# Expert-weighting stage (`weigh`): PSUM divided between the dense partial products and running sums for the gathered token blocks

A Trainium2 kernel in raw Bass, reviewed for correctness before it was run.

## The reference

~~~python
import math
import jax, jax.numpy as jnp
from jax import lax
import numpy as np
D_MODEL = 1024
BATCH = 1
SEQ = 1024
DEPTH = 1
CHUNK = 64
Q_BLOCK = 128
HEAD_DIM = 64
DA_HEADS = 4
DA_VDIM = 2 * HEAD_DIM
DA_QK_WIDTH = DA_HEADS * 2 * HEAD_DIM
DA_WIDTH = DA_HEADS * DA_VDIM
SB_HEADS = 8
SB_WIDTH = SB_HEADS * HEAD_DIM
MIX_WIDTH = DA_WIDTH + SB_WIDTH
IN_WIDTH = 2 * DA_QK_WIDTH + DA_WIDTH + 3 * SB_WIDTH
ROPE_THETA = 500000.0
ROPE_DIM = HEAD_DIM // 4
PEER_HEADS = 8
PEER_QDIM = 256
PEER_HALF = PEER_QDIM // 2
N_KEYS = 128
N_EXPERTS = N_KEYS * N_KEYS
PEER_TOPK = 16
PEER_TOKEN_BLOCK = 128
EPS = 1e-6
kernel_name = "hybrid_diffattn_stickbreaking_peer"
def rmsnorm(x, g):
    xf = x.astype(jnp.float32)
    return xf * lax.rsqrt(jnp.mean(xf * xf, axis=-1, keepdims=True) + EPS) * g.astype(jnp.float32)
def rope_tables(seq):
    pos = jnp.arange(seq, dtype=jnp.float32)
    inv_freq = 1.0 / (ROPE_THETA ** (jnp.arange(0, ROPE_DIM, 2, dtype=jnp.float32) / ROPE_DIM))
    ang = pos[:, None] * inv_freq[None, :]
    return jnp.cos(ang), jnp.sin(ang)
def partial_rope(t, cos, sin):
    half = ROPE_DIM // 2
    t1 = t[..., :half]
    t2 = t[..., half:ROPE_DIM]
    return jnp.concatenate([t1 * cos - t2 * sin, t2 * cos + t1 * sin, t[..., ROPE_DIM:]], axis=-1)
def diff_attention(q, k, v, lam, sub_g, lambda_init):
    seq = q.shape[3]
    scale = HEAD_DIM ** -0.5
    outs = []
    for i in range(seq // Q_BLOCK):
        q0 = i * Q_BLOCK
        kend = q0 + Q_BLOCK
        s = jnp.einsum('bhcqd,bhckd->bhcqk', q[:, :, :, q0:kend], k[:, :, :, :kend]) * scale
        qpos = jnp.arange(q0, kend)
        kpos = jnp.arange(kend)
        mask = (kpos[None, :] // CHUNK) <= (qpos[:, None] // CHUNK)
        p = jax.nn.softmax(jnp.where(mask, s, -jnp.inf), axis=-1)
        w = p[:, :, 0] - lam * p[:, :, 1]
        outs.append(jnp.einsum('bhqk,bhkd->bhqd', w, v[:, :, :kend]))
    o = jnp.concatenate(outs, axis=2)
    return rmsnorm(o, sub_g) * (1.0 - lambda_init)
def stick_breaking_attention(q, k, v):
    seq = q.shape[2]
    scale = HEAD_DIM ** -0.5
    outs = []
    for i in range(seq // Q_BLOCK):
        q0 = i * Q_BLOCK
        kend = q0 + Q_BLOCK
        z = jnp.einsum('bhqd,bhkd->bhqk', q[:, :, q0:kend], k[:, :, :kend]) * scale
        qpos = jnp.arange(q0, kend)
        kpos = jnp.arange(kend)
        mask = kpos[None, :] < qpos[:, None]
        log_keep = jnp.where(mask, jax.nn.log_sigmoid(-z), 0.0)
        suffix = lax.cumsum(log_keep, axis=z.ndim - 1, reverse=True)
        log_a = jax.nn.log_sigmoid(z) + (suffix - log_keep)
        a = jnp.where(mask, jnp.exp(log_a), 0.0)
        outs.append(jnp.einsum('bhqk,bhkd->bhqd', a, v[:, :, :kend]))
    return jnp.concatenate(outs, axis=2)
def peer(xn, wq, keys, u, v):
    b, s, d = xn.shape
    t = b * s
    xt = xn.reshape(t, d)
    q = (xt @ wq.astype(jnp.float32)).reshape(t, PEER_HEADS, 2, PEER_HALF)
    sc = jnp.einsum('thcd,hcnd->thcn', q, keys.astype(jnp.float32))
    v1, i1 = lax.top_k(sc[:, :, 0], PEER_TOPK)
    v2, i2 = lax.top_k(sc[:, :, 1], PEER_TOPK)
    cand = (v1[..., :, None] + v2[..., None, :]).reshape(t, PEER_HEADS, PEER_TOPK * PEER_TOPK)
    best, ci = lax.top_k(cand, PEER_TOPK)
    e = (jnp.take_along_axis(i1, ci // PEER_TOPK, axis=-1) * N_KEYS
         + jnp.take_along_axis(i2, ci % PEER_TOPK, axis=-1))
    g = jax.nn.softmax(best, axis=-1)
    nb = t // PEER_TOKEN_BLOCK
    xb = xt.reshape(nb, PEER_TOKEN_BLOCK, d)
    eb = e.reshape(nb, PEER_TOKEN_BLOCK, PEER_HEADS * PEER_TOPK)
    gb = g.reshape(nb, PEER_TOKEN_BLOCK, PEER_HEADS * PEER_TOPK)
    def block(args):
        xx, ee, gg = args
        hid = jnp.einsum('td,tkd->tk', xx, u[ee].astype(jnp.float32))
        act = jax.nn.gelu(hid, approximate=False) * gg
        return jnp.einsum('tk,tkd->td', act, v[ee].astype(jnp.float32))
    out = lax.map(block, (xb, eb, gb))
    return out.reshape(b, s, d)
def setup_inputs(seed: int = 0) -> dict:
    key = jax.random.key(seed)
    ks = jax.random.split(key, 12)
    f32 = jnp.float32
    nrm = lambda k, shp, sc: jax.random.normal(k, shp, f32) * sc
    return {
        "x": nrm(ks[0], (BATCH, SEQ, D_MODEL), 1.0),
        "norm1_g": 1.0 + nrm(ks[1], (DEPTH, D_MODEL), 0.02),
        "w_in": nrm(ks[2], (DEPTH, D_MODEL, IN_WIDTH), D_MODEL ** -0.5),
        "da_qk_norm_g": 1.0 + nrm(ks[3], (DEPTH, 2, HEAD_DIM), 0.02),
        "da_lambda": nrm(ks[4], (DEPTH, 4, HEAD_DIM), 0.1),
        "da_subln_g": 1.0 + nrm(ks[5], (DEPTH, DA_VDIM), 0.02),
        "w_out": nrm(ks[6], (DEPTH, MIX_WIDTH, D_MODEL), MIX_WIDTH ** -0.5),
        "norm2_g": 1.0 + nrm(ks[7], (DEPTH, D_MODEL), 0.02),
        "peer_wq": nrm(ks[8], (DEPTH, D_MODEL, PEER_HEADS * PEER_QDIM), D_MODEL ** -0.5),
        "peer_keys": nrm(ks[9], (DEPTH, PEER_HEADS, 2, N_KEYS, PEER_HALF), PEER_HALF ** -0.5),
        "peer_u": nrm(ks[10], (DEPTH, N_EXPERTS, D_MODEL), D_MODEL ** -0.5),
        "peer_v": nrm(ks[11], (DEPTH, N_EXPERTS, D_MODEL), PEER_HEADS ** -0.5),
    }
def reference(x, norm1_g, w_in, da_qk_norm_g, da_lambda, da_subln_g, w_out, norm2_g,
              peer_wq, peer_keys, peer_u, peer_v):
    b, s, _ = x.shape
    cos, sin = rope_tables(s)
    splits = [DA_QK_WIDTH, 2 * DA_QK_WIDTH, 2 * DA_QK_WIDTH + DA_WIDTH,
              2 * DA_QK_WIDTH + DA_WIDTH + SB_WIDTH, 2 * DA_QK_WIDTH + DA_WIDTH + 2 * SB_WIDTH]
    h_res = x.astype(jnp.float32)
    for l in range(DEPTH):
        lambda_init = 0.8 - 0.6 * math.exp(-0.3 * l)
        hn = rmsnorm(h_res, norm1_g[l])
        proj = hn @ w_in[l].astype(jnp.float32)
        qa, ka, va, qb, kb, vb = jnp.split(proj, splits, axis=-1)
        qa = qa.reshape(b, s, DA_HEADS, 2, HEAD_DIM).transpose(0, 2, 3, 1, 4)
        ka = ka.reshape(b, s, DA_HEADS, 2, HEAD_DIM).transpose(0, 2, 3, 1, 4)
        va = va.reshape(b, s, DA_HEADS, DA_VDIM).transpose(0, 2, 1, 3)
        qa = partial_rope(rmsnorm(qa, da_qk_norm_g[l, 0]), cos, sin)
        ka = partial_rope(rmsnorm(ka, da_qk_norm_g[l, 1]), cos, sin)
        lp = da_lambda[l].astype(jnp.float32)
        lam = jnp.exp(jnp.sum(lp[0] * lp[1])) - jnp.exp(jnp.sum(lp[2] * lp[3])) + lambda_init
        oa = diff_attention(qa, ka, va, lam, da_subln_g[l], lambda_init)
        qb = qb.reshape(b, s, SB_HEADS, HEAD_DIM).transpose(0, 2, 1, 3)
        kb = kb.reshape(b, s, SB_HEADS, HEAD_DIM).transpose(0, 2, 1, 3)
        vb = vb.reshape(b, s, SB_HEADS, HEAD_DIM).transpose(0, 2, 1, 3)
        ob = stick_breaking_attention(qb, kb, vb)
        mix = jnp.concatenate([oa.transpose(0, 2, 1, 3).reshape(b, s, DA_WIDTH),
                               ob.transpose(0, 2, 1, 3).reshape(b, s, SB_WIDTH)], axis=-1)
        h_res = h_res + mix @ w_out[l].astype(jnp.float32)
        h_res = h_res + peer(rmsnorm(h_res, norm2_g[l]), peer_wq[l], peer_keys[l], peer_u[l], peer_v[l])
    return h_res.astype(x.dtype)
_drawn_inputs = setup_inputs
def setup_inputs(seed=0):
    import zlib
    import numpy as np
    out = dict(_drawn_inputs(seed))
    spreads = {}
    factors = {'da_lambda': 126.824, 'da_subln_g': 2.898, 'norm2_g': 4.259}
    for name, (base, spread) in spreads.items():
        noise = np.random.default_rng([zlib.crc32(name.encode()), seed]).standard_normal(out[name].shape)
        drawn = base * np.exp(spread * noise) if base else spread * noise
        out[name] = __import__('jax').numpy.asarray(drawn.astype(out[name].dtype))
    for name, factor in factors.items():
        out[name] = (out[name] * factor).astype(out[name].dtype)
    return out
~~~

## The kernel before

This version passed the check below.

Parts that the change does not touch are left out, as marked.

~~~python
import concourse.bass as bass
from concourse import mybir
from contextlib import ExitStack
F = mybir.dt.float32
R = mybir.dt.float32r
U32 = mybir.dt.uint32
ACT = mybir.ActivationFunctionType
ALU = mybir.AluOpType
AX = mybir.AxisListType
P = 128
T = 1024
D = 1024
C = D // P
TB = T // P
HALF = 512
PEER_HEADS = 8
K = 16
NK = 128
PICKS = PEER_HEADS * K
GB = 2
TD = T - GB * P
LOW = -3.0e38
EPS = 1e-6
def project(nc, a_hi, a_lo, ident, cos_d, sin_d, x_d, norm_g_d, w_d, qk_g_d, qT_d, kT_d, v_d):
    G = 6
    ITEMS = 8
    HD = 64
    NH = HALF // HD
    ROT = HD // 4 // 2
    with ExitStack() as c:
        def sb(name, shape, dt=F):
            return c.enter_context(nc.sbuf_tensor(name, shape, dt))
        def sem(name):
            return c.enter_context(nc.semaphore(name))
# ... lines 35 to 51 left out
        tr_ps = c.enter_context(nc.psum_tensor("tr_ps", [P, 2, C, P], F))
        pr_ps = c.enter_context(nc.psum_tensor("pr_ps", [P, 4, HALF], F))
# ... lines 54 to 66 left out
        pr_ok = sem("pr_ok")
        copied = sem("copied")
        sq_ok = sem("qk_sq_ok")
        qss_ok = sem("qss_ok")
# ... lines 71 to 150 left out
        def _(act):
# ... lines 152 to 176 left out
            for g in range(G):
                for k in range(ITEMS):
                    n = ITEMS * g + k
                    if g < 2:
                        act.wait_ge(pr_ok, n + 1)
                        act.activation(qk[:, g, k], pr_ps[:, n % 4], ACT.Copy)
                        if n >= 2:
                            act.wait_ge(qss_ok, n - 1)
                        act.activation(sq[:, n % 2], pr_ps[:, n % 4], ACT.Square).then_inc(copied, 1)
                    else:
                        slot = out_slot(stored)
# ... lines 188 to 202 left out
        def _(dve):
# ... lines 204 to 224 left out
            for g in range(2):
                for k in range(ITEMS):
                    n = ITEMS * g + k
                    dve.wait_ge(copied, n + 1)
                    dve.tensor_reduce(qk_ss[:, g, k], sq[:, n % 2].rearrange("p (h d) -> p h d", d=HD), AX.X,
                                      ALU.add).then_inc(qss_ok, 1)
# ... lines 231 to 258 left out
        def _(pe):
# ... lines 260 to 266 left out
            def item(g, k):
                n = ITEMS * g + k
                if 4 <= n < 4 + 2 * ITEMS:
                    pe.wait_ge(copied, n - 3)
                if n >= 4 + 2 * ITEMS:
                    pe.wait_ge(st_ok, stores_until(n - 4))
# ... lines 273 to 301 left out
STORED_BEFORE = {1: 0, 2: 16}
def route(nc, a_hi, a_lo, x_first, ident, x_d, w_out_d, norm_g_d, wq_d, keysT_d, h_d, score_d):
    G = 6
    ITEMS = 8
    KEYS = 2 * PEER_HEADS
    with ExitStack() as c:
        def sb(name, shape, dt=F):
            return c.enter_context(nc.sbuf_tensor(name, shape, dt))
        def sem(name):
            return c.enter_context(nc.semaphore(name))
# ... lines 312 to 323 left out
        tr_ps = c.enter_context(nc.psum_tensor("tr_ps3", [P, C, P], F))
        pr_ps = c.enter_context(nc.psum_tensor("pr_ps3", [P, 4, HALF], F))
        sc_ps = c.enter_context(nc.psum_tensor("sc_ps", [P, 2, 4, NK], F))
# ... lines 327 to 350 left out
        SCORED = 4 * ITEMS
# ... lines 352 to 546 left out
def hidden(nc, x_hi, x_lo, x_first, iota, iota16, ident, uT_d, u_d, score_d, hid_d, gate_d, pick_v, pick_act,
           blocks=TB):
    H = PEER_HEADS
    SLOTS = 16
    TOK = P // SLOTS
    BATCH = TOK // 2
    STAGE = 64
    PER = STAGE // TOK
    PARTS = 4
    RANKS = 13
    LOOKS = 8
    W = TD // 2
    NO_GATES = GB * SLOTS
    LAG = (SLOTS // 2, SLOTS)
    with ExitStack() as c:
        def sb(name, shape, dt=F):
            return c.enter_context(nc.sbuf_tensor(name, shape, dt))
        def sem(name):
            return c.enter_context(nc.semaphore(name))
# ... lines 566 to 587 left out
        tick = sb("tick", [P, 1])
        pick_u = sb("pick_u", [P, GB, PICKS], U32)
        pick_share = sb("pick_share", [P, GB, PICKS])
        found = sb("found", [P, GB, D])
        hid_ps = c.enter_context(nc.psum_tensor("hid_ps", [P, 2, 2, HALF], F))
        gate_ps = c.enter_context(nc.psum_tensor("gate_ps", [P, TOK, NK], F))
        turn_ps = c.enter_context(nc.psum_tensor("turn_ps", [P, 4, P], F))
# ... lines 595 to 623 left out
        def _(sp):
            def load_u(j):
                sp.dma_start(u_raw[:, :, :], uT_d[bass.ds(j, 1)].rearrange("o p c i -> p (o c) i"))\
                    .then_inc(u_in, 16)
            def load_scores(tb):
                sp.dma_start(score[:, :, :],
                             score_d[bass.ds(tb, 1)].rearrange("o t (h n) -> t (o h) n", n=NK))\
                    .then_inc(score_in, 16)
            def store_gates(tb, s, n):
                cols = slice(n * NK // PARTS, (n + 1) * NK // PARTS)
                sp.wait_ge(gate_ok, (tb - GB) * SLOTS + s + PER)
                sp.dma_start(gate_d[bass.ds(2 * (tb - GB) + s // PER, 1), :, cols].rearrange("o i j t -> i (o j) t"),
                             stage[:, s // PER, cols]).then_inc(stage_out[s // PER], 16)
            def body(tb, phase, ahead, last):
                for s in range(SLOTS):
# ... lines 639 to 651 left out
                    sp.wait_ge(hid_ok, j + 1)
                    sp.dma_start(hid_d[bass.ds(j, 1)].rearrange("o i t -> i (o t)"),
                                 hid[:, s % 2]).then_inc(hid_out[s % 2], 16)
                    if s % PER < PARTS and s >= PER and phase >= GB:
# ... lines 656 to 674 left out
        def _(act):
# ... lines 676 to 711 left out
            for g in range(GB):
                act.wait_ge(dotted[g], PICKS - LAG[g])
                act.wait_ge(late_dotted[g], LAG[g])
            act.activation(pick_act[:, :, :], pick_act[:, :, :], ACT.Gelu).then_inc(pick_gelu, 1)
        @block.gpsimd
        def _(pool):
# ... lines 718 to 721 left out
            def gather(g, n):
                if n:
                    pool.wait_ge(dotted[g], n)
                else:
                    pool.wait_ge(kept, g + 1)
                pool.indirect_dma_start(found[:, g], None, u_d,
                                        bass.IndirectOffsetOnAxis(ap=pick_u[:, g, n:n + 1], axis=0))\
                    .then_inc(found_in[g], 16)
            def gather_late(g, n):
                if n:
                    pool.wait_ge(late_dotted[g], n)
                else:
                    pool.wait_ge(looked, LOOKS * blocks)
                k = PICKS - LAG[g] + n
                pool.indirect_dma_start(late(g), None, u_d,
                                        bass.IndirectOffsetOnAxis(ap=pick_u[:, g, k:k + 1], axis=0))\
                    .then_inc(late_in[g], 16)
            def body(tb, phase, last):
# ... lines 740 to 753 left out
        def _(dve):
# ... lines 755 to 864 left out
            TABLES = 2
# ... lines 866 to 917 left out
            def dot(g, n):
                dve.wait_ge(found_in[g], 16 * (n + 1))
                dve.scalar_tensor_tensor(out=found[:, g], in0=found[:, g], scalar=1.0, in1=x_first[:, g],
                                         op0=ALU.mult, op1=ALU.mult,
                                         accum_out=pick_act[:, g, bass.ds(n, 1)]).then_inc(dotted[g], 1)
            def dot_late(g, n):
                k = PICKS - LAG[g] + n
                dve.wait_ge(late_in[g], 16 * (n + 1))
                dve.scalar_tensor_tensor(out=late(g), in0=late(g), scalar=1.0, in1=x_first[:, g],
                                         op0=ALU.mult, op1=ALU.mult,
                                         accum_out=pick_act[:, g, k:k + 1]).then_inc(late_dotted[g], 1)
            def body(tb, phase, last):
                for s in range(SLOTS):
# ... lines 931 to 957 left out
            for g in range(GB):
                dot(g, PICKS - LAG[g] - 1)
            for g, n in late_picks(SLOTS - 1):
                dot_late(g, n)
            dve.wait_ge(pick_gelu, 1)
            dve.tensor_tensor(pick_act[:, :, :], pick_act[:, :, :], pick_share[:, :, :], ALU.mult)
        @block.tensor
        def _(pe):
# ... lines 966 to 1001 left out
def attend(nc, ident, mask_da_d, mask_sb_d, mix_hi, mix_lo, lam_d, sub_g_d, qT_d, kT_d, v_d):
    HEADS_A = 4
    HEADS_B = 8
    HD = 64
    units = [(h, i) for h in range(HEADS_A) for i in range(TB)]
    units_b = [(h, i) for h in range(HEADS_B) for i in range(TB)]
    NA = len(units)
    NB = len(units_b)
    SCALE = HD ** -0.5
    LAMBDA_INIT = 0.8 - 0.6
    PER = 4
# ... lines 1013 to 1019 left out
    with ExitStack() as c:
        def sb(name, shape, dt=F):
            return c.enter_context(nc.sbuf_tensor(name, shape, dt))
        def sem(name):
            return c.enter_context(nc.semaphore(name))
# ... lines 1025 to 1050 left out
        s_ps = c.enter_context(nc.psum_tensor("s_ps", [P, 2, T], F))
        wT_ps = c.enter_context(nc.psum_tensor("wT_ps", [P, 2, PER, P], F))
        o_ps = c.enter_context(nc.psum_tensor("o_ps", [P, HALF], F))
        oT_ps = c.enter_context(nc.psum_tensor("oT_ps", [P, HALF], F))
# ... lines 1055 to 1094 left out
        ALL_A = pieces_before(units, NA)
# ... lines 1096 to 1237 left out
                dve.wait_ge(sq_ok, h + 1)
                if h >= 1:
                    dve.wait_ge(rstd_ok, h)
                dve.tensor_reduce(var[:, 0], osq[:, :, :], AX.X, ALU.add).then_inc(var_ok, 1)
                dve.wait_ge(var_ok, 2 * h + 1)
                dve.tensor_scalar(var[:, 0], var[:, 0], 1.0 / P, EPS, ALU.mult, ALU.add).then_inc(var_ok, 1)
            def normed(h):
                dve.wait_ge(rstd_ok, h + 1)
                dve.tensor_tensor(o[:, h % 2], o[:, h % 2], var[:, 1].unsqueeze(2).to_broadcast([P, TB, P]),
                                  ALU.mult).then_inc(on_ok, 1)
                dve.wait_ge(on_ok, 2 * h + 1)
                dve.tensor_tensor(o[:, h % 2], o[:, h % 2], sub_g[:, :].unsqueeze(1).to_broadcast([P, TB, P]),
                                  ALU.mult).then_inc(on_ok, 1)
            def mix_low(h, half):
                s = slice(half * HALF, (half + 1) * HALF)
                dve.wait_ge(hi_ok, 2 * h + half + 1)
                dve.tensor_tensor(mix_lo[:, h, s], oT_ps[:, :], mix_hi[:, h, s].bitcast(F),
                                  ALU.subtract).then_inc(lo_ok, 1)
            dve.wait_ge(mask_in, 32)
            dve.tensor_copy(unit[:, :], ident[:, :])
            dve.tensor_copy(mask[:, :, :], mask_raw[:, :, :]).then_inc(mask_ok, 1)
            dve.memset(ones[:, :], 1.0)
            dve.wait_ge(small_in, 32)
            dve.tensor_tensor(lam_prod[:, :, :], lam[:, 0:4:2], lam[:, 1:4:2], ALU.mult).then_inc(lam_ok, 1)
            dve.wait_ge(lam_ok, 1)
            dve.tensor_reduce(lam_sum[:, :], lam_prod[:, :, :], AX.X, ALU.add).then_inc(lam_ok, 1)
            dve.wait_ge(lam_exp_ok, 1)
            dve.tensor_tensor(neg_lam[:, :], lam_exp[:, 1:2], lam_exp[:, 0:1], ALU.subtract).then_inc(lam_ok, 1)
            dve.tensor_scalar(sub_g[:, :], sub_g[:, :], 1.0 - LAMBDA_INIT, None, ALU.mult)
            dve.wait_ge(lam_ok, 3)
            dve.tensor_scalar(neg_lam[:, :], neg_lam[:, :], -LAMBDA_INIT, None, ALU.add).then_inc(lam_ok, 1)
            dve.wait_ge(lam_ok, 4)
            for u in range(NA + 3):
                if u < NA:
                    peaks(u)
                if 1 <= u <= NA:
                    combine_parts(u - 1)
                if u >= 3:
                    output(u - 3)
                if u >= TB + 4 and (u - 4) % TB == 0:
                    mean_square((u - 4) // TB - 1)
                    normed((u - 4) // TB - 1)
                for half in range(2):
                    if u >= TB + 6 and (u - 6 - 2 * half) % TB == 0:
                        mix_low((u - 6) // TB - 1, half)
            mean_square(HEADS_A - 1)
            normed(HEADS_A - 1)
            for half in range(2):
                mix_low(HEADS_A - 1, half)
            def logs(n):
                h, i = units_b[n]
                w = slice(0, (i + 1) * P)
                dve.wait_ge(ln_ok, n + 1)
                dve.scalar_tensor_tensor(out=soft[:, n % 2, w], in0=z_ps(n)[:, w], scalar=0.0,
                                         in1=soft[:, n % 2, w], op0=ALU.max, op1=ALU.add).then_inc(soft_ok, 1)
                dve.wait_ge(soft_ok, n + 1)
                if n >= 2:
                    dve.wait_ge(tb_ok, pieces_before(units_b, n - 1))
                dve.tensor_tensor_scan(logw[:, n % 2, w][:, ::-1], ones[:, w], soft[:, n % 2, w][:, ::-1],
                                       0.0, ALU.mult, ALU.subtract).then_inc(scan_ok, 1)
                dve.wait_ge(scan_ok, n + 1)
                dve.tensor_tensor(logw[:, n % 2, w], z_ps(n)[:, w], logw[:, n % 2, w],
                                  ALU.add).then_inc(log_ok, 1)
            def take_pieces_b(n):
                h, i = units_b[n]
                for m, blocks in enumerate(pieces(i)):
                    at = pieces_before(units_b, n) + m
                    dve.wait_ge(tb_ok, at + 1)
                    if at >= 4:
                        dve.wait_ge(pvb_ok, at - 3)
                    else:
                        dve.wait_ge(pv_ok, ALL_A)
                    dve.tensor_copy(wT[:, at % 4, 0:len(blocks)],
                                    wT_ps[:, at % 2, 0:len(blocks)]).then_inc(wTb_ok, 1)
            def mix_low_b(k):
                h, half = k // 2, k % 2
                rows = slice((h % 2) * HD, (h % 2) * HD + HD)
                s = slice(half * HALF, (half + 1) * HALF)
                dve.wait_ge(hib_ok, k + 1)
                dve.tensor_tensor(mix_lo[rows, 4 + h // 2, s], o_half(k)[rows, :],
                                  mix_hi[rows, 4 + h // 2, s].bitcast(F), ALU.subtract).then_inc(lob_ok, 1)
            for n in range(NB + 4):
                if n < NB:
                    logs(n)
                if 1 <= n <= NB:
                    take_pieces_b(n - 1)
                if n >= 7 and (n - 3) % 4 == 0:
                    mix_low_b((n - 3) // 4 - 1)
        @block.tensor
        def _(pe):
            def scores(out, rows, buf, i, kind):
                q = qT[rows, buf, i * P:(i + 1) * P]
                for a, b in spans(i):
                    pe.matmul(out[:, a:b], q, kT[rows, buf, a:b], start=True, stop=True)
                pe.matmul(out[:, i * P:(i + 1) * P], q, kT[rows, buf, i * P:(i + 1) * P], start=True, stop=False)
                return pe.matmul(out[:, i * P:(i + 1) * P], unit[:, :], mask[:, kind], start=False, stop=True)
            def scores_a(u):
                h, i = units[u]
                for part in range(2):
                    m = 2 * u + part
                    if i == 0 and part == 0:
                        pe.wait_ge(qk_in[h % 2], 32 * (h // 2 + 1))
                    if m >= 2:
                        pe.wait_ge(p_ok, m - 1)
                    scores(s_ps[:, m % 2], slice(part * HD, part * HD + HD), h % 2, i, 0).then_inc(s_ok, 1)
            pe.wait_ge(mask_ok, 1)
            def turn(us, u, w, taken, done):
                h, i = us[u]
                for n, blocks in enumerate(pieces(i)):
                    at = pieces_before(us, u) + n
                    if at >= 2:
                        pe.wait_ge(taken, at - 1)
                    for k, b in enumerate(blocks):
                        last = pe.transpose(wT_ps[:, at % 2, k], w[:, b * P:(b + 1) * P], ident[:, :])
                    last.then_inc(done, 1)
            def values_a(u):
                h, i = units[u]
                if u >= 1:
                    pe.wait_ge(o_ok, u)
                for n, blocks in enumerate(pieces(i)):
                    at = pieces_before(units, u) + n
                    pe.wait_ge(wT_ok, at + 1)
                    for k, b in enumerate(blocks):
                        last = pe.matmul(o_ps[:, 0:P], wT[:, at % 4, k], v[:, b, h * P:(h + 1) * P],
                                         start=b == 0, stop=b == i)
                    last.then_inc(pv_ok, 1)
            def turn_head(h, half):
                pe.wait_ge(on_ok, 2 * h + 2)
                if h or half:
                    pe.wait_ge(lo_ok, 2 * h + half)
                for k in range(4):
                    last = pe.transpose(oT_ps[:, k * P:(k + 1) * P], o[:, h % 2, 4 * half + k], ident[:, :])
                last.then_inc(oT_ok, 1)
            for u in range(NA + 3):
                if u < NA:
                    scores_a(u)
                if 2 <= u <= NA + 1:
                    pe.wait_ge(w_ok, u - 1)
                    turn(units, u - 2, prob[:, (u - 2) % 3, 0], wT_ok, t_ok)
                if u == 3:
                    pe.wait_ge(v_in, 16)
                if u >= 3:
                    values_a(u - 3)
                for half in range(2):
                    if u >= TB + 5 and (u - 5 - 2 * half) % TB == 0:
                        turn_head((u - 5) // TB - 1, half)
            for half in range(2):
                turn_head(HEADS_A - 1, half)
            def scores_b(n):
                h, i = units_b[n]
                pair = HEADS_A + h // 2
                if i == 0 and h % 2 == 0:
                    pe.wait_ge(qk_in[pair % 2], 32 * (pair // 2 + 1))
                if h or i >= 4:
                    pe.wait_ge(log_ok, n - z_before(i) + 1)
                rows = slice((h % 2) * HD, (h % 2) * HD + HD)
                scores(z_ps(n), rows, pair % 2, i, 1).then_inc(z_ok, 1)
            def values_b(n):
                h, i = units_b[n]
                k = 2 * h + i // 4
                rows = slice((h % 2) * HD, (h % 2) * HD + HD)
                if i % 4 == 0 and k >= 2:
                    pe.wait_ge(lob_ok, k - 1)
                out = o_half(k)[rows, (i % 4) * P:(i % 4) * P + P]
                for m, blocks in enumerate(pieces(i)):
                    at = pieces_before(units_b, n) + m
                    pe.wait_ge(wTb_ok, at + 1)
                    for j, b in enumerate(blocks):
                        last = pe.matmul(out, v[:, b, 512 + h * HD:512 + (h + 1) * HD], wT[:, at % 4, j],
                                         start=b == 0, stop=b == i)
                    last.then_inc(pvb_ok, 1)
            pe.wait_ge(lo_ok, 2 * HEADS_A)
            pe.wait_ge(wT_ok, ALL_A)
            pe.wait_ge(p_ok, 2 * NA)
            scores_b(0)
            for n in range(NB + 2):
                if n + 1 < NB:
                    scores_b(n + 1)
                if 1 <= n <= NB:
                    pe.wait_ge(a_ok, n)
                    turn(units_b, n - 1, logw[:, (n - 1) % 2], wTb_ok, tb_ok)
                if n >= 2:
                    values_b(n - 2)
def weigh(nc, v_d, hid_d, gate_d, h_d, pick_v, pick_act, out_d):
    J = 2
    STAGE = 64
    GROUPS = NK // J
    DENSE = TB - GB
    PICK = PICKS // GROUPS
    PAIRS = GROUPS // 2
    BANKS = 4
    with ExitStack() as c:
        def sb(name, shape, dt=F):
            return c.enter_context(nc.sbuf_tensor(name, shape, dt))
        def sem(name):
            return c.enter_context(nc.semaphore(name))
        acc = sb("acc", [P, TB, D])
        v_raw = sb("v_raw", [P, 2, J, D])
        v_hi = sb("v_hi", [P, 2, J, D], R)
        v_lo = sb("v_lo", [P, 2, J, D], R)
        act_in = sb("act_in", [P, 2, J, TD])
        gate_in = sb("gate_in", [P, 2, TD // STAGE, J, STAGE])
        a_hi = sb("act_hi", [P, 2, J, TD], R)
        a_lo = sb("act_lo", [P, 2, J, TD], R)
        pick_now = sb("pick_now4", [P, 2, GB, PICK], U32)
        found = sb("found4", [P, 2, GB, PICK, D])
        part = c.enter_context(nc.psum_tensor("part", [P, BANKS, D], F))
        h_in = sem("h_in")
        v_in = [sem("v_in0"), sem("v_in1")]
        a_in = [sem("a_in0"), sem("a_in1")]
        gated = sem("gated")
        v_hi_ok = sem("v_hi_ok")
        v_lo_ok = sem("v_lo_ok")
        a_hi_ok = sem("act_hi_ok")
        a_lo_ok = sem("act_lo_ok")
        part_ok = sem("part_ok")
        added = sem("acc_added")
        pick_ok = sem("pick_ok4")
        found_in = [[sem(f"found4_in{s}{n}") for n in range(PICK)] for s in range(2)]
        picked = [sem("picked0"), sem("picked1")]
        out_ok = sem("out_ok")
        block = c.enter_context(nc.Block())
        @block.sync
        def _(sp):
            def load(p, s, first):
                g = 2 * p + s
                cols = bass.ds(J * g, J)
                if not first:
                    sp.wait_ge(v_lo_ok, g - 1)
                sp.dma_start(v_raw[:, s], v_d[cols].rearrange("j i d -> i j d")).then_inc(v_in[s], 16)
                if not first:
                    sp.wait_ge(a_lo_ok, g - 1)
                sp.dma_start(act_in[:, s], hid_d[cols].rearrange("j i t -> i j t")).then_inc(a_in[s], 16)
                sp.dma_start(gate_in[:, s], gate_d[:, :, cols, :].rearrange("q i j t -> i q j t"))\
                    .then_inc(a_in[s], 16)
            load(0, 0, True)
            load(0, 1, True)
            sp.dma_start(acc[:, :, :], h_d.rearrange("(b p) d -> p b d", p=P)).then_inc(h_in, 16)
            with sp.Fori(1, PAIRS) as p:
                load(p, 0, False)
                load(p, 1, False)
            for tb in list(range(GB, TB)) + list(range(GB)):
                if tb >= GB:
                    sp.wait_ge(added, DENSE * (GROUPS - 1) + tb - GB + 1)
                else:
                    sp.wait_ge(picked[tb], PICKS)
                sp.dma_start(out_d[tb * P:(tb + 1) * P, :], acc[:, tb]).then_inc(out_ok, 16)
            sp.wait_ge(out_ok, 16 * TB)
        @block.scalar
        def _(act):
            def high(p, s, first):
                g = 2 * p + s
                act.wait_ge(v_in[s], 16 * p + 16)
                if not first:
                    act.wait_ge(part_ok, DENSE * (g - 1))
                act.activation(v_hi[:, s], v_raw[:, s], ACT.Copy).then_inc(v_hi_ok, 1)
                act.wait_ge(gated, g + 1)
                act.activation(a_hi[:, s], act_in[:, s], ACT.Copy).then_inc(a_hi_ok, 1)
            high(0, 0, True)
            high(0, 1, True)
            with act.Fori(1, PAIRS) as p:
                high(p, 0, False)
                high(p, 1, False)
        @block.gpsimd
        def _(pool):
            def low(p, s):
                g = 2 * p + s
                pool.wait_ge(pick_ok, g + 1)
                pool.wait_ge(v_hi_ok, g + 1)
                pool.tensor_tensor(v_lo[:, s], v_raw[:, s], v_hi[:, s].bitcast(F),
                                   ALU.subtract).then_inc(v_lo_ok, 1)
                for n in range(PICK):
                    for b in range(GB):
                        pool.indirect_dma_start(found[:, s, b, n], None, v_d.rearrange("j i d -> (j i) d"),
                                                bass.IndirectOffsetOnAxis(ap=pick_now[:, s, b, n:n + 1], axis=0))\
                            .then_inc(found_in[s][n], 16)
                pool.wait_ge(a_hi_ok, g + 1)
                pool.tensor_tensor(a_lo[:, s], act_in[:, s], a_hi[:, s].bitcast(F),
                                   ALU.subtract).then_inc(a_lo_ok, 1)
            with pool.Fori(0, PAIRS) as p:
                low(p, 0)
                low(p, 1)
        @block.vector
        def _(dve):
            def gates(p, s):
                dve.wait_ge(a_in[s], 32 * p + 32)
                a = act_in[:, s].rearrange("p j (q t) -> p j q t", t=STAGE)
                dve.tensor_tensor(a, a, gate_in[:, s].rearrange("p q j t -> p j q t"),
                                  ALU.mult).then_inc(gated, 1)
            def adds(g, first, last):
                for n in range(first, last):
                    dve.wait_ge(part_ok, DENSE * g + n + 1)
                    dve.tensor_tensor(acc[:, GB + n], acc[:, GB + n], part[:, n % BANKS], ALU.add).then_inc(added, 1)
            def add_pick(p, s, n, first):
                k = PICK * (2 * p + s) + n
                dve.wait_ge(found_in[s][n], 16 * GB * (p + 1))
                for b in range(GB):
                    if not first:
                        dve.wait_ge(picked[b], k)
                    dve.scalar_tensor_tensor(out=acc[:, b], in0=found[:, s, b, n],
                                             scalar=pick_act[:, b, bass.ds(k, 1)], in1=acc[:, b],
                                             op0=ALU.mult, op1=ALU.add).then_inc(picked[b], 1)
            def hand_out(p, s):
                if not (isinstance(p, int) and p == 0):
                    for b in range(GB):
                        dve.wait_ge(picked[b], PICK * (2 * p + s - 1))
                dve.tensor_copy(pick_now[:, s], pick_v[:, :, bass.ds(PICK * (2 * p + s), PICK)])\
                    .then_inc(pick_ok, 1)
            def body(p, first, last):
                for s in range(2):
                    g = 2 * p + s
                    adds(g, 0, 2)
                    if not (last and s == 1):
                        gates(p + s, 1 - s)
                    adds(g, 2, 3)
                    add_pick(p, s, 0, first and s == 0)
                    adds(g, 3, 5)
                    add_pick(p, s, 1, False)
                    adds(g, 5, DENSE)
                    if not last:
                        hand_out(p + 1, s)
            hand_out(0, 0)
            hand_out(0, 1)
            gates(0, 0)
            dve.wait_ge(h_in, 16)
            body(0, True, False)
            with dve.Fori(1, PAIRS - 1) as p:
                body(p, False, False)
            body(PAIRS - 1, False, True)
        @block.tensor
        def _(pe):
            def group(p, s, first):
                g = 2 * p + s
                pe.wait_ge(v_lo_ok, g + 1)
                pe.wait_ge(a_lo_ok, g + 1)
                for tb in range(DENSE):
                    if tb >= BANKS:
                        pe.wait_ge(added, DENSE * g + tb - BANKS + 1)
                    elif not first:
                        before = tb + BANKS if tb + BANKS < DENSE else tb
                        pe.wait_ge(added, DENSE * (g - 1) + before + 1)
                    rows = slice(tb * P, (tb + 1) * P)
                    passes = [(a, v, j) for j in range(J) for a, v in ((a_hi, v_hi), (a_hi, v_lo), (a_lo, v_hi))]
                    for m, (a, v, j) in enumerate(passes):
                        for n in range(2):
                            cols = slice(n * HALF, (n + 1) * HALF)
                            last = pe.matmul(part[:, tb % BANKS, cols], a[:, s, j, rows], v[:, s, j, cols],
                                             start=m == 0, stop=m == len(passes) - 1)
                    last.then_inc(part_ok, 1)
            group(0, 0, True)
            group(0, 1, False)
            with pe.Fori(1, PAIRS) as p:
                group(p, 0, False)
                group(p, 1, False)
def load_constants(nc, pairs):
    with ExitStack() as c:
        const_in = c.enter_context(nc.semaphore("const_in"))
        block = c.enter_context(nc.Block())
        @block.sync
        def _(sp):
            for sbuf, dram in pairs:
                sp.dma_start(sbuf[:, :], dram).then_inc(const_in, 16)
            sp.wait_ge(const_in, 16 * len(pairs))
def layer(nc, x, norm1_g, w_in, qk_norm_g, lam, subln_g, w_out, norm2_g, wq, keysT, uT, u, v, ident_d, iota_d,
          mask_da_d, mask_sb_d, cos_d, sin_d, out):
    def dram(name, shape):
        return nc.dram_tensor(name, shape, F, kind="Internal").ap()
    qT_d = dram("qT_d", [8, P, T])
    kT_d = dram("kT_d", [8, P, T])
    val_d = dram("val_d", [T, D])
    h_d = dram("h_d", [T, D])
    score_d = dram("score_d", [TB, P, 2 * PEER_HEADS * NK])
    hid_d = dram("hid_d", [NK, P, TD])
    gate_d = dram("gate_d", [TD // 64, P, NK, 64])
    with ExitStack() as outer:
        pick_v = outer.enter_context(nc.sbuf_tensor("pick_v", [P, GB, PICKS], U32))
        pick_act = outer.enter_context(nc.sbuf_tensor("pick_act", [P, GB, PICKS], F))
        with ExitStack() as c:
            def sb(name, shape, dt=F):
                return c.enter_context(nc.sbuf_tensor(name, shape, dt))
            side_hi = sb("side_hi", [P, C, T], R)
            side_lo = sb("side_lo", [P, C, T], R)
            ident = sb("ident", [P, P])
            iota = sb("iota", [P, NK])
            load_constants(nc, [(ident, ident_d), (iota, iota_d)])
            project(nc, side_hi, side_lo, ident, cos_d, sin_d, x, norm1_g, w_in, qk_norm_g, qT_d, kT_d, val_d)
            attend(nc, ident, mask_da_d, mask_sb_d, side_hi, side_lo, lam, subln_g, qT_d, kT_d, val_d)
            x_first = sb("x_first", [P, GB, D])
            route(nc, side_hi, side_lo, x_first, ident, x, w_out, norm2_g, wq, keysT, h_d, score_d)
            hidden(nc, side_hi, side_lo, x_first, iota, iota[:, 0:K], ident, uT, u, score_d, hid_d, gate_d,
                   pick_v, pick_act)
        weigh(nc, v, hid_d, gate_d, h_d, pick_v, pick_act, out)
def kernel(x, norm1_g, w_in, da_qk_norm_g, da_lambda, da_subln_g, w_out, norm2_g, peer_wq, peer_keys,
           peer_u, peer_v):
    import numpy as np
    import concourse.bacc as bacc
    from concourse.bass_utils import run_bass_kernel_spmd
    contiguous = np.ascontiguousarray
    rope_dim = 16
    inv_freq = (1.0 / (500000.0 ** (np.arange(0, rope_dim, 2, dtype=np.float32) / rope_dim))).astype(np.float32)
    angle = np.arange(T, dtype=np.float32)[:, None] * inv_freq[None]
    pos = np.arange(P)
    masked = np.float32(-2.0 ** 100)
    arrays = {
        "x": np.asarray(x)[0],
        "norm1_g": np.asarray(norm1_g)[0],
        "w_in": np.asarray(w_in)[0],
        "qk_norm_g": np.asarray(da_qk_norm_g)[0],
        "lam": np.asarray(da_lambda)[0],
        "subln_g": np.asarray(da_subln_g)[0],
        "w_out": np.asarray(w_out)[0],
        "norm2_g": np.asarray(norm2_g)[0],
        "wq": np.asarray(peer_wq)[0],
        "keysT": np.asarray(peer_keys)[0].reshape(2 * PEER_HEADS, NK, P).transpose(0, 2, 1),
        "uT": np.asarray(peer_u)[0].reshape(P, NK, C, P).transpose(1, 3, 2, 0),
        "u": np.asarray(peer_u)[0],
        "v": np.asarray(peer_v)[0].reshape(P, NK, D).transpose(1, 0, 2),
        "ident": np.eye(P, dtype=np.float32),
        "iota": np.broadcast_to(np.arange(NK, dtype=np.float32), (P, NK)),
        "mask_da": np.where(pos[None] // 64 <= pos[:, None] // 64, np.float32(0), masked),
        "mask_sb": np.where(pos[None] < pos[:, None], np.float32(0), masked),
        "cos": np.cos(angle),
        "sin": np.sin(angle),
    }
    nc = bacc.Bacc("TRN2", target_bir_lowering=False, num_devices=1)
    feed, args = {}, []
    for name, a in arrays.items():
        a = contiguous(a)
        feed[f"in_{name}"] = a
        args.append(nc.dram_tensor(f"in_{name}", a.shape, mybir.dt.from_np(a.dtype), kind="ExternalInput").ap())
    out = nc.dram_tensor("out_0", (T, D), F, kind="ExternalOutput").ap()
    layer(nc, *args, out)
    r = run_bass_kernel_spmd(nc, [feed], core_ids=[0])
    return r.results[0]["out_0"].reshape(1, T, D)
~~~

## The change

The first `GB` token blocks add up gathered expert rows on the Vector engine, and until now that sum lived in `acc` in SBUF. The change keeps it in a PSUM tensor, `first_sum`. It is seeded from `acc[:, 0:GB]` once `h` has arrived, updated by each pick, and copied back to `acc` before the store. To make room, the ring of dense partial products `part` shrinks from four slots to two. Each pick then has one SBUF tensor input instead of two, which keeps the Vector engine off the SBUF read interface it shares with GpSimd.

~~~diff
--- before.py
+++ after.py
@@ -1424,9 +1424,9 @@
     GROUPS = NK // J
     DENSE = TB - GB
     PICK = PICKS // GROUPS
     PAIRS = GROUPS // 2
-    BANKS = 4
+    BANKS = 2
     with ExitStack() as c:
         def sb(name, shape, dt=F):
             return c.enter_context(nc.sbuf_tensor(name, shape, dt))
         def sem(name):
@@ -1441,9 +1441,12 @@
         a_lo = sb("act_lo", [P, 2, J, TD], R)
         pick_now = sb("pick_now4", [P, 2, GB, PICK], U32)
         found = sb("found4", [P, 2, GB, PICK, D])
         part = c.enter_context(nc.psum_tensor("part", [P, BANKS, D], F))
+        first_sum = c.enter_context(nc.psum_tensor("first_sum", [P, GB, D], F))
         h_in = sem("h_in")
+        seeded = sem("seeded")
+        copied = sem("first_copied")
         v_in = [sem("v_in0"), sem("v_in1")]
         a_in = [sem("a_in0"), sem("a_in1")]
         gated = sem("gated")
         v_hi_ok = sem("v_hi_ok")
@@ -1479,9 +1482,9 @@
             for tb in list(range(GB, TB)) + list(range(GB)):
                 if tb >= GB:
                     sp.wait_ge(added, DENSE * (GROUPS - 1) + tb - GB + 1)
                 else:
-                    sp.wait_ge(picked[tb], PICKS)
+                    sp.wait_ge(copied, tb + 1)
                 sp.dma_start(out_d[tb * P:(tb + 1) * P, :], acc[:, tb]).then_inc(out_ok, 16)
             sp.wait_ge(out_ok, 16 * TB)
         @block.scalar
         def _(act):
@@ -1533,10 +1536,10 @@
                 dve.wait_ge(found_in[s][n], 16 * GB * (p + 1))
                 for b in range(GB):
                     if not first:
                         dve.wait_ge(picked[b], k)
-                    dve.scalar_tensor_tensor(out=acc[:, b], in0=found[:, s, b, n],
-                                             scalar=pick_act[:, b, bass.ds(k, 1)], in1=acc[:, b],
+                    dve.scalar_tensor_tensor(out=first_sum[:, b], in0=found[:, s, b, n],
+                                             scalar=pick_act[:, b, bass.ds(k, 1)], in1=first_sum[:, b],
                                              op0=ALU.mult, op1=ALU.add).then_inc(picked[b], 1)
             def hand_out(p, s):
                 if not (isinstance(p, int) and p == 0):
                     for b in range(GB):
@@ -1559,12 +1562,17 @@
             hand_out(0, 0)
             hand_out(0, 1)
             gates(0, 0)
             dve.wait_ge(h_in, 16)
+            dve.tensor_copy(first_sum[:, :, :], acc[:, 0:GB]).then_inc(seeded, 1)
+            dve.wait_ge(seeded, 1)
             body(0, True, False)
             with dve.Fori(1, PAIRS - 1) as p:
                 body(p, False, False)
             body(PAIRS - 1, False, True)
+            for b in range(GB):
+                dve.wait_ge(picked[b], PICKS)
+                dve.tensor_copy(acc[:, b], first_sum[:, b]).then_inc(copied, 1)
         @block.tensor
         def _(pe):
             def group(p, s, first):
                 g = 2 * p + s
~~~

## The check

The check is the build for the chip, then a run in the instruction-level simulator with its race detector on. The run must end, and the outputs must be finite and agree with the reference within bounds. The ways it can end:

A. it passes
B. a data race: two accesses to the same memory (SBUF, PSUM or DRAM) that nothing orders, a PSUM bank conflict among them
C. a semaphore race: a wait that different increments can meet, or an increment or clear that is not ordered with a wait and can change what the wait sees
D. deadlock or hang: instructions wait on each other for ever, whether the build finds the cycle, the simulator stops, or the run times out
E. NaN or inf turns up in an output or on the way
F. wrong values: finite, but they differ from the reference by more than the check allows
G. a read of memory that was never written or still holds another tile's data, or an access out of bounds
H. the build refuses the kernel: no space, an operand or instruction that the hardware rules do not allow, or a check of the builder such as low-precision accumulation
I. the chip stops the program with an error

## The review, before the run

**Space.** `part` is [P, 2, 1024] fp32, 8 KiB per partition or four banks. `first_sum` is also 8 KiB. Together they fill the 16 KiB exactly, and they share no bank, so PE writes to `part` do not collide with DVE work on `first_sum`. `project` already fills PSUM the same way.

**Operands.** The pick has `in0` in SBUF and `in1` and `out` in PSUM. That is one PSUM tensor input with 4-byte writes, which the Trainium skill's PSUM page allows. Everything starts at partition 0.

**Seed.** DVE waits `h_in` ≥ 16, copies, increments `seeded`, and waits for 1 before `body`. `first_sum` is therefore written before it is read.

**Picks.** `picked[b]` gets PICK × GROUPS = 2 × 64 = 128 = PICKS increments. Pick k waits for `picked[b]` ≥ k, and the copy-out waits for PICKS. This is safe.

**Stores.** SP waits `copied` ≥ tb + 1. The two increments come in order from one engine. This is safe.

**`found` and `pick_now`.** They are still guarded by `hand_out`'s wait on `picked[b]` ≥ PICK·(g−1). This part is unchanged and safe.

**The `part` ring (PE writes, DVE `adds` reads).** DENSE = 6, and the slot is `tb % BANKS`. Inside a group, `pe.wait_ge(added, DENSE * g + tb - BANKS + 1)` makes tb = 2 wait for the add of tb = 0, and so on up to tb = 5, which waits for the add of tb = 3. That is right for two slots.

Across groups the guard is `before = tb + BANKS if tb + BANKS < DENSE else tb`. It names the previous group's last user of a slot only when no slot is used three times per group.
- BANKS = 4: tb 0 and 1 give before = 4 and 5, and tb 2 and 3 give 2 and 3. All four are the last users.
- BANKS = 2: slot 0 is used by tb 0, 2 and 4, and slot 1 by tb 1, 3 and 5. The formula gives before = 2 and 3, but the last users are 4 and 5.

Take g = 1, `group(0, 1, False)`. For tb = 0 PE waits `added` ≥ 3, and for tb = 1 it waits ≥ 4. It needs 5 and 6. Those waits add nothing, because tb = 4 and tb = 5 of group 0 had already waited for 3 and 4. PE can finish group 0 and start new products in `part[:, 0]` while DVE has yet to read tb = 4 from it.

**Could another wait order it?**
- `a_lo_ok` ≥ 2 leads back through `a_hi_ok` to `gated` ≥ 2. `gates(0, 1)` comes after `adds(g, 0, 2)` only, so it implies two adds.
- `v_lo_ok` ≥ 2 leads to `v_hi_ok` and `pick_ok` ≥ 2. `hand_out(0, 1)` runs before `body` begins.
- In steady state, `pick_ok` ≥ g+1 comes from the end of DVE's body for g−2, so it does not cover the adds of g−1.

No path reaches adds 4 and 5 of the previous group. The same hole recurs at every group up to g = 63. PE's tb = 2 then waits on an add of the new group, so only tb 0 and 1 are exposed.

**Effect.** This is a PE write against a DVE read of the same PSUM bytes and banks, with no semaphore between them. DVE also runs gates and four picks among its adds, so it can lag. If PE overtakes, token blocks 6 and 7 lose a partial product and take another one early. A detector that follows ordering reports it whether or not the timing happens to work out. A correct guard waits for the add of `DENSE - BANKS + tb`, valid here because 6 is a multiple of 2.

**Deadlock.** PE needs only earlier adds, and gates for g+1 need only tb 0 and 1 of g. There is no cycle.

**Numerics.** The sum is fp32 in the same order, so it is unchanged.

Least trusted place: the `before` expression in `group`, left as it was while `BANKS` became 2.

A 4%, B 89%, C 1%, D 1%, E 0.5%, F 2%, G 0.5%, H 1.5%, I 0.5%.

Forecast: B.

## The result

The version failed with a data race.

~~~text
PsumBankConflict: PSUM bank conflict (core 0): DVE READ(part) and the earlier PE WRITE(part) both use PSUM bank 0, partitions 0-31, and nothing orders them: the earlier instruction is PE instruction #10945 and engine DVE is only synchronized with PE instructions through #10926. Two engines may not access one 2048-byte PSUM bank within the same 32-partition quadrant at the same time, reads included and whether or not their bytes overlap (here partitions 0-127 on PE and 0-127 on DVE): the bank is one single-ported RAM per partition and the hardware does not arbitrate. On trn2 the NEFF runs to completion and NRT reports TRAINIUM_NC_ERROR_TYPE_PSUM_COLLISION (NRT_EXEC_COMPLETED_WITH_ERR, code 1004), a colliding read can return corrupted data and a colliding Activation or DVE write is mostly dropped; measured for every pairing of a PE write, an Activation read or write and a DVE read or write in one block, clean across quadrants and across banks. Order the two with a semaphore wait, or put them on different banks. (neuron-cc's scheduler fences such pairs, in a pass concourse does not run; Tile serializes the accesses to each PSUM bank.)
Prior Instruction I-18302 :  PE Matmult out=[dt.float32@part_set:[[2048, 128], [1, 512]]] in=[dt.float32r@v_hi_set+3072:[[4096, 128], [1, 512]], dt.float32r@act_hi_set+2304:[[3072, 128], [1, 128]]] start_tensor_calc=False stop_tensor_calc=False tile_size=(128, 128) tile_position=(0, 0) 
Current Instruction I-17954 : DVE TensorTensor wait:S[part_ok]>=5 out=[dt.float32@acc_set+6144:[[8192, 128], [1, 1024]]] in=[dt.float32@acc_set+6144:[[8192, 128], [1, 1024]], dt.float32@part_set:[[2048, 128], [1, 1024]]] op=AluOpType.add  update:S[acc_added]++1
~~~

## The repair

A later version passed the same check. Against the failing version:

~~~diff
--- before.py
+++ after.py
@@ -1573,23 +1573,20 @@
                 dve.wait_ge(picked[b], PICKS)
                 dve.tensor_copy(acc[:, b], first_sum[:, b]).then_inc(copied, 1)
         @block.tensor
         def _(pe):
             def group(p, s, first):
                 g = 2 * p + s
                 pe.wait_ge(v_lo_ok, g + 1)
                 pe.wait_ge(a_lo_ok, g + 1)
                 for tb in range(DENSE):
-                    if tb >= BANKS:
+                    if not (first and tb < BANKS):
                         pe.wait_ge(added, DENSE * g + tb - BANKS + 1)
-                    elif not first:
-                        before = tb + BANKS if tb + BANKS < DENSE else tb
-                        pe.wait_ge(added, DENSE * (g - 1) + before + 1)
                     rows = slice(tb * P, (tb + 1) * P)
                     passes = [(a, v, j) for j in range(J) for a, v in ((a_hi, v_hi), (a_hi, v_lo), (a_lo, v_hi))]
                     for m, (a, v, j) in enumerate(passes):
                         for n in range(2):
                             cols = slice(n * HALF, (n + 1) * HALF)
                             last = pe.matmul(part[:, tb % BANKS, cols], a[:, s, j, rows], v[:, s, j, cols],
                                              start=m == 0, stop=m == len(passes) - 1)
                     last.then_inc(part_ok, 1)
             group(0, 0, True)
~~~

## Why

**The fault.** `BANKS` became 2, but this guard in `group` kept its old form:

`before = tb + BANKS if tb + BANKS < DENSE else tb`
`pe.wait_ge(added, DENSE * (g - 1) + before + 1)`

It has to name the add that last read the slot in the previous group. With `DENSE` = 6 and four slots, tb = 0 to 3 give 4, 5, 2 and 3, which are the last users. With two slots, each slot is used three times per group: slot 0 by tb = 0, 2, 4 and slot 1 by tb = 1, 3, 5. The formula adds `BANKS` only once, so tb = 0 and 1 give 2 and 3 where 4 and 5 are needed.

**The message, decoded.**
- **DVE side.** The instruction waits `S[part_ok]>=5`, which is `DENSE * g + n + 1` with g = 0 and n = 4. Its output `acc_set+6144` is 6 × 1024, so it is `acc[:, GB + 4]`. It reads all 1024 columns of `part[:, 0]`, which are banks 0 and 1.
- **PE side.** `v_hi_set+3072` is s = 1, j = 1, column 0, because 2048 + 1024 = 3072. `act_hi_set+2304` is s = 1, j = 1, row offset 0, because 1536 + 768 = 2304. This is `group(0, 1, False)`, g = 1, tb = 0, pass m = 3, first column half. That agrees with both start and stop being False.
- **Distance.** After the last matmul of group 0's tb = 4 come the 12 matmuls of tb = 5, then 7 matmuls of g = 1 up to this one. If the numbers count only matmuls there, 12 + 7 = 19 equals 10945 − 10926.

**Order of events.** PE finishes group 0. Its tb = 5 needed only `added` ≥ 4. For g = 1, tb = 0, the guard asks for `added` ≥ 3, which has long been met. PE starts writing `part[:, 0]` while DVE has not yet made its fifth add, n = 4.

The other waits do not close the gap. `a_lo_ok` leads back to `gated`, and `gates` comes after only two adds of the body. `pick_ok` ≥ 2 is met before the body begins.

By m = 3 the start matmul of m = 0 has already replaced bank 0. A read after that takes group 1's product for token block 2, finished or not, into token block 6, at least in that half of the columns.

**The repair.** Only the condition and the removed `elif` matter. Every tb except the first two of group 0 now waits `DENSE * g + tb - BANKS + 1`. For g = 1 that is 5 at tb = 0 and 6 at tb = 1, exactly the adds of tb = 4 and tb = 5. For any g it equals `DENSE * (g - 1) + (DENSE - BANKS + tb) + 1`. This cures the fault: PE cannot write the slot until its last reader has finished. Group 0's tb 0 and 1 rightly skip the wait, since the slots are unused.

The new line is right because 6 is a multiple of 2. With `BANKS` = 4 it would ask for `added` ≥ 3 at g = 1, tb = 0, where 5 is needed (not run).

**Unrelated lines.** The repair leaves `first_sum`, `seeded`, `copied`, the seeding copy, the copy-back and the store's wait as they were, and the check passed with them.

**Not settled.** Only the first conflict is reported. By the arithmetic, slot 1 and every later group have the same hole (not run). Whether the final output would have left its bounds is also not shown.

## On a chip

Yes, it can do harm: no semaphore keeps PE out of the slot before DVE has read it, so DVE can add another token block's product, and if the two accesses coincide the Trainium skill's PSUM page says the hardware does not arbitrate, reports status 1004 and mostly corrupts the read. This rests on the code and that page; how often real timing would let PE get that far ahead is not shown.

## The review in hindsight

The review was right. The deciding step was to write out the slot users under both ring sizes: "The formula gives before = 2 and 3, but the last users are 4 and 5." It then put in g = 1 and found that the waits of 3 and 4 had already been met inside group 0. Tracing `a_lo_ok` and `v_lo_ok` back to their sources ruled out indirect ordering. The reported pair, g = 1 tb = 0 against the add of group 0's tb = 4, is the one it named, and the guard it proposed is algebraically the repair's.

One phrase is loose: "lose a partial product and take another one early". The product that replaces tb = 4's in slot 0 is tb = 0 of the next group, which belongs to token block 2. Token block 6 would receive a foreign product, not one of its own ahead of time.

## What to carry to other kernels

When a change alters the number of slots in a ring, recompute every wait that names the slot's previous user, above all the one that crosses from one outer trip to the next. List the users of each slot for one whole trip and check that the wait names the last of them, since a formula that fits six items over four slots can be wrong over two, and the reverse. Then follow the other waits back to their increments before trusting that something else orders the pair.
